# A change to a kernel

A Trainium2 kernel in Tile. Each change is traced through the code before it is run; then its result is given, and at the end why.

## The inputs

From the reference program:

~~~python
D_MODEL = 1024
BATCH = 1
SEQ = 512
DEPTH = 2
N_MIXERS = 2
CHUNK = 64
RMS_EPS = 1e-6
RWKV_HEAD = 64
RWKV_HEADS = D_MODEL // RWKV_HEAD
DECAY_LORA = max(32, int(round(1.8 * D_MODEL ** 0.5 / 32)) * 32)
A_LORA = max(32, int(round(1.8 * D_MODEL ** 0.5 / 32)) * 32)
GATE_LORA = max(32, int(round(0.6 * D_MODEL ** 0.8 / 32)) * 32)
GN_EPS = 64e-5
N_SHIFT_MIX = 6
SGU_BLOCK = 128
D_SGU = D_MODEL
SGU_GROUPS = 8
SGU_GROUP_DIM = D_SGU // SGU_GROUPS
LN_EPS = 1e-5
D_FF = -(-8 * D_MODEL // (3 * 256)) * 256
N_A = (DEPTH + 1) // N_MIXERS + (0 if N_MIXERS == 2 else 0)
N_B = DEPTH // N_MIXERS
kernel_name = "rwkv7_sgu_interleaved_sandwich_trunk"
_drawn_inputs = setup_inputs
def setup_inputs(seed: int = 0) -> dict:
    key = jax.random.key(seed)
    ks = jax.random.split(key, 32)
    D = D_MODEL
    nrm = lambda k, shape, scale: jax.random.normal(k, shape, jnp.float32) * scale
    return {
        "x": nrm(ks[0], (BATCH, SEQ, D), 1.0),
        "norm_gains": 1.0 + nrm(ks[1], (DEPTH, 4, D), 0.1),
        "rwkv_mix": jax.random.uniform(ks[2], (N_A, N_SHIFT_MIX, D), jnp.float32),
        "rwkv_w_rkv": nrm(ks[3], (N_A, 3, D, D), D ** -0.5),
        "rwkv_w0": jax.random.uniform(ks[4], (N_A, D), jnp.float32, -6.5, -1.5),
        "rwkv_w1": nrm(ks[5], (N_A, D, DECAY_LORA), D ** -0.5),
        "rwkv_w2": nrm(ks[6], (N_A, DECAY_LORA, D), 0.5 * DECAY_LORA ** -0.5),
        "rwkv_a0": nrm(ks[7], (N_A, D), 0.1),
        "rwkv_a1": nrm(ks[8], (N_A, D, A_LORA), D ** -0.5),
        "rwkv_a2": nrm(ks[9], (N_A, A_LORA, D), 0.5 * A_LORA ** -0.5),
        "rwkv_g1": nrm(ks[10], (N_A, D, GATE_LORA), D ** -0.5),
        "rwkv_g2": nrm(ks[11], (N_A, GATE_LORA, D), GATE_LORA ** -0.5),
        "rwkv_k_k": 0.85 + nrm(ks[12], (N_A, D), 0.05),
        "rwkv_k_a": 1.0 + nrm(ks[13], (N_A, D), 0.05),
        "rwkv_r_k": -0.04 + nrm(ks[14], (N_A, RWKV_HEADS, RWKV_HEAD), 0.02),
        "rwkv_gn_w": 1.0 + nrm(ks[15], (N_A, D), 0.1),
        "rwkv_gn_b": nrm(ks[16], (N_A, D), 0.02),
        "rwkv_w_o": nrm(ks[17], (N_A, D, D), D ** -0.5),
        "sgu_w_in": nrm(ks[18], (N_B, D, 2 * D_SGU), D ** -0.5),
        "sgu_b_in": nrm(ks[19], (N_B, 2 * D_SGU), 0.02),
        "sgu_ln_w": 1.0 + nrm(ks[20], (N_B, D_SGU), 0.1),
        "sgu_ln_b": nrm(ks[21], (N_B, D_SGU), 0.02),
        "sgu_ws": nrm(ks[22], (N_B, SGU_GROUPS, SGU_BLOCK, SGU_BLOCK), SGU_BLOCK ** -0.5),
        "sgu_bs": 1.0 + nrm(ks[23], (N_B, SGU_GROUPS, SGU_BLOCK), 0.1),
        "sgu_w_out": nrm(ks[24], (N_B, D_SGU, D), D_SGU ** -0.5),
        "ffn_w_gate": nrm(ks[25], (DEPTH, D, D_FF), D ** -0.5),
        "ffn_w_up": nrm(ks[26], (DEPTH, D, D_FF), D ** -0.5),
        "ffn_w_down": nrm(ks[27], (DEPTH, D_FF, D), D_FF ** -0.5),
    }
def setup_inputs(seed=0):
    import zlib
    import numpy as np
    out = dict(_drawn_inputs(seed))
    spreads = {}
    factors = {'rwkv_w1': 3.001,
     'rwkv_w2': 2.974,
     'rwkv_gn_b': 2.967,
     'sgu_b_in': 4.129,
     'sgu_ln_b': 7.808}
    for name, (base, spread) in spreads.items():
        noise = np.random.default_rng([zlib.crc32(name.encode()), seed]).standard_normal(out[name].shape)
        drawn = base * np.exp(spread * noise) if base else spread * noise
        out[name] = __import__('jax').numpy.asarray(drawn.astype(out[name].dtype))
    for name, factor in factors.items():
        out[name] = (out[name] * factor).astype(out[name].dtype)
    return out
~~~

## The kernel

This version passes the check below. Parts that the changes do not touch are left out, as marked.

~~~python
from contextlib import ExitStack
import concourse.bass as bass
import concourse.tile as tile
from concourse import mybir
from concourse.masks import make_identity
F32 = mybir.dt.float32
F32R = mybir.dt.float32r
I32 = mybir.dt.int32
AF = mybir.ActivationFunctionType
ALU = mybir.AluOpType
P = 128
T = 512
D = 1024
KT = D // P
TT = T // P
H2 = 8
C = 64
NC = T // C
DFF = 2816
NJ = DFF // P
RMS_EPS = 1e-6
GN_EPS = 64e-5
LN_EPS = 1e-5
LN_HALF = -0.6931471805599453
BANKS_RWKV = dict(pa=(0,), pl=(1, 2), pt=(3, 4), pb=(5, 6), pe=(0, 7, 3, 4), us=(0,), yp=(7,), mp=(5,), pf=(6,),
                  h0=(1, 3, 5, 7), h1=(2, 4, 0, 6), tr=(1, 2))
BANKS_F0 = dict(tr=(1, 2), gu=(3, 4, 7, 6), R=(3, 4), Q=(5, 0), Z=(7, 6), h0=(1, 2, 4, 0), h1=(3, 5, 7, 6))
BANKS_SGU = dict(tr=(1, 2), pa=(3, 5, 7, 6), h0=(1, 2, 4, 0), h1=(3, 5, 7, 6))
BANKS_F1 = dict(tr=(1, 2), gu=(4, 0, 7, 6), R=(4, 0), Q=(3, 5), Z=(7, 6), h0=(1, 2, 0, 5), h1=(4, 3, 7, 6))
SLOTS = 20
E2 = 7
PLAN = "P0 E0 P1 E1 P2 E2 P3 E3 X0 F0 B0 F1 V0 V1 V2 V3 B1 S0 F2 S1 F3 N0 B2 N1 B3 S2 N2 S3 N3".split()
XV = "xxxessss"
XSLOTS = 13
LAG = 2
PLAIN = (3, 2)
CROSS = (4, 4)
CROSS_ORDER = ("p1p5p62374", "p1p5p62374")
DECAY = 0.5 * 0.6065306597126334
class Norm:
    def __init__(self, trunk, col):
        self.k, self.col = trunk, col
        self.hT, self.xts, self.y = [], [], []
    def step(self, tt, xt):
        k, nc = self.k, self.k.nc
        if not self.hT:
            self.hT = [k.slot([P, 2, T], F32R, "hT") for _ in range(KT)]
        self.xts.append(xt)
        tok = slice(tt * P, (tt + 1) * P)
        gain = lambda kt: k.vec[self.col][:, kt:kt + 1]
        for srcs in k.rows_T(xt, lambda n: k.bank("tr", n)):
            for kt, src in srcs:
                nc.scalar.activation(self.hT[kt][:, 0, tok], src, AF.Copy, scale=gain(kt))
            for kt, src in srcs:
                nc.vector.scalar_tensor_tensor(self.hT[kt][:, 1, tok], src, gain(kt), self.hT[kt][:, 0, tok].bitcast(F32),
                                               op0=ALU.mult, op1=ALU.subtract)
    def finish(self):
        k = self.k
        junk = k.sm.tile([P, D], F32, name="hn", tag="hn", bufs=2)
        for xt in self.xts:
            s = [k.sumsq(xt[:, c:c + 512], junk[:, c:c + 512]) for c in (0, 512)]
            y = k.sm.tile([P, 1], F32, name="y2", tag="y2", bufs=8)
            self.y.append(k.rsqrt1(s[1], k.part(s[0], 1.0 / D, RMS_EPS), 1.0 / D, y))
    def row(self):
        k, nc = self.k, self.k.nc
        t = k.sm.tile([P, D], F32, name="hn", tag="hn", bufs=2)
        yb, dg = t[:, 0:T], t[:, T:2 * T]
        pt = k.bank("tr", "yb")
        for tt in range(TT):
            nc.gpsimd.tensor_scalar(dg[:, tt * P:(tt + 1) * P], k.ident, self.y[tt][:, 0:1], None, op0=ALU.mult)
        nc.tensor.matmul(pt, k.ones, dg, start=True, stop=True)
        nc.scalar.copy(yb, pt)
        return yb
class Quads:
    def __init__(self, trunk, norm, yb):
        self.k, self.norm, self.yb = trunk, norm, yb
        self.b = {}
    def split(self, name, src, tag="x"):
        k = self.k
        hi, lo = (k.slot([P, 4, 256], F32R, "bc", tag) for _ in range(2))
        k.split(hi, lo, src)
        self.b[name] = (hi, lo)
    def raw(self, j, l):
        k, v = self.k, self.k.nc.vector
        tok = slice(256 * l, 256 * l + 256)
        t = k.slot([P, 4, 256], F32, "braw", "x")
        for n in range(4):
            h = self.norm.hT[4 * j + n]
            v.tensor_tensor(t[:, n], h[:, 0, tok].bitcast(F32), h[:, 1, tok].bitcast(F32), op=ALU.add)
        v.tensor_tensor(t, t, self.yb[:, tok].unsqueeze(1).broadcast_to([P, 4, 256]), op=ALU.mult)
        return t
    def first(self):
        self.b11 = self.raw(0, 0)
        self.split(1, self.b11, "s")
        self.b21 = self.raw(1, 0)
        self.split(2, self.b21, "s")
    def second(self):
        k, v = self.k, self.k.nc.vector
        b11, b21, b12 = self.b11, self.b21, self.raw(0, 1)
        t1 = k.slot([P, 4, 256], F32, "tsum", "x")
        v.tensor_tensor(t1, b11, b12, op=ALU.subtract)
        self.split(5, t1, "s")
        b22 = self.raw(1, 1)
        v.tensor_tensor(b12, b22, b12, op=ALU.subtract)
        v.scalar_tensor_tensor(b11, b12, -1.0, b11, op0=ALU.mult, op1=ALU.subtract)
        self.split(6, b11)
        self.split(7, b12)
        self.split(3, b22)
        v.scalar_tensor_tensor(b21, b11, -1.0, b21, op0=ALU.mult, op1=ALU.subtract)
        self.split(4, b21)
class Trunk:
    def __init__(self, ctx, tc, ins, out):
# ... lines 113 to 117 left out
        self.const = ep(tc.tile_pool(name="const", bufs=1))
        self.wp = ep(tc.tile_pool(name="wp", bufs=2))
        self.xp = ep(tc.tile_pool(name="xp", bufs=TT))
        self.f0p = ep(tc.tile_pool(name="f0p", bufs=2))
        self.gp = ep(tc.tile_pool(name="gp", bufs=2))
        self.sm = ep(tc.tile_pool(name="sm", bufs=4))
        self.sp = ep(tc.tile_pool(name="sp", bufs=1))
        self.wx, self.nw = None, 0
        self.side = nc.vector
        self.ps = ep(tc.tile_pool(name="ps", bufs=1, space=bass.MemoryType.PSUM))
        self.tags, self.turn = BANKS_RWKV, {}
        self.ident = self.const.tile([P, P], F32, name="ident")
        make_identity(nc, self.ident)
        self.ones = self.const.tile([P, P], F32, name="ones")
        nc.gpsimd.memset(self.ones, 1.0)
        nc.scalar.activation(self.small("rr"), self.ones[:, 0:1], AF.Sqrt)
    def bank(self, tag, name):
        use = self.tags[tag]
        n = self.turn.get(use, 0)
        self.turn[use] = n + 1
        return self.ps.tile([P, 512], F32, name=name, tag=f"b{use[n % len(use)]}", bufs=1)
    def pa(self, name="pa"):
        return self.bank("pa", name)
    def pb(self, name="pb"):
        return self.bank("pb", name)
    def accs(self, half):
        return [self.bank("h1" if half else "h0", "acc") for _ in range(TT)]
    def slot(self, shape, dt, name, tag="s"):
        if tag == "x":
            return self.sx.tile(shape, dt, name=name, tag="x", bufs=XSLOTS)
        return self.sp.tile(shape, dt, name=name, tag="s", bufs=SLOTS)
    def split(self, hi, lo, src):
        self.nc.scalar.copy(hi, src)
        self.nc.vector.tensor_tensor(lo, src, hi.bitcast(F32), op=ALU.subtract)
    def weight(self, src, pool=False, spare=None):
        nc = self.nc
        shape = [P] + list(src.shape[1:])
        raw = self.wp.tile(shape, F32, name="wraw", tag="wraw", bufs=2)
        nc.sync.dma_start(out=raw, in_=src)
        self.nw += 1
        wp = self.wx if self.wx and self.nw % 2 else self.wp
        if spare:
            hi, lo = (spare(n, shape, F32R) for n in ("whi", "wlo"))
        else:
            hi = wp.tile(shape, F32R, name="whi", tag="whi", bufs=2)
            lo = wp.tile(shape, F32R, name="wlo", tag="wlo", bufs=2)
# ... lines 164 to 166 left out
        else:
            self.split(hi, lo, raw)
        return hi, lo
    def mm3(self, out, lhs, rhs, start, stop, resumed=False):
        def mm(l, r, start, stop):
            self.nc.tensor.matmul(out, l, r, start=start, stop=stop, skip_group_check=resumed)
        mm(lhs[0], rhs[0], start, False)
        mm(lhs[0], rhs[1], False, False)
        mm(lhs[1], rhs[0], False, stop)
    def rsqrt(self, ss, n, scale, eps):
        nc, sm = self.nc, self.sm
        v = nc.vector
        a = sm.tile([P, n], F32, name="nr_a", tag="nr_a")
        v.tensor_scalar(a, ss, scale, eps, op0=ALU.mult, op1=ALU.add)
        h = sm.tile([P, n], I32, name="nr_h", tag="nr_h")
        v.tensor_scalar(h, a.bitcast(I32), 1, None, op0=ALU.arith_shift_right)
        y = sm.tile([P, n], F32, name="nr_y", tag="nr_y")
        v.tensor_scalar(y.bitcast(I32), h, -1.0, float(0x5F3759DF), op0=ALU.mult, op1=ALU.add)
        t = sm.tile([P, n], F32, name="nr_t", tag="nr_t")
# ... lines 186 to 190 left out
    def rsqrtn(self, ss, n, scale, eps):
        sm, v = self.sm, self.nc.vector
        c, r, m = (sm.tile([P, n], F32, name=t, tag=t) for t in ("nr_a", "nr_y", "nr_t"))
        v.tensor_scalar(c, ss, scale, eps, op0=ALU.mult, op1=ALU.add)
        self.nc.scalar.activation(r, c, AF.Sqrt)
        v.reciprocal(r, r)
        v.tensor_tensor(m, r, r, op=ALU.mult)
        v.scalar_tensor_tensor(m, m, -0.5, c, op0=ALU.mult, op1=ALU.mult)
        v.scalar_tensor_tensor(r, m, 1.5, r, op0=ALU.add, op1=ALU.mult)
        return r
    def bcast_row(self, row):
        t = self.gp.tile([P, D], F32, name="gain", tag="gain", bufs=2)
        self.nc.gpsimd.dma_start(out=t, in_=row.partition_broadcast(P))
        return t
    def small(self, name):
        return self.sm.tile([P, 1], F32, name=name, tag=name, bufs=6 if name in ("rc", "rh") else 4)
    def sumsq(self, src, junk):
        s = self.small("ss")
        self.nc.scalar.activation(junk, src, AF.Square, accum_out=s)
        return s
    def part(self, s, scale, eps):
        g = self.side
        c, h = self.small("rc"), self.small("rh")
        g.tensor_scalar(c, s, scale, eps, op0=ALU.mult, op1=ALU.add)
        g.tensor_scalar(h, s, -0.5 * scale, -0.5 * eps, op0=ALU.mult, op1=ALU.add)
        return c, h
    def rsqrt1(self, s, part, scale, y=None):
        nc, v = self.nc, self.nc.vector
        c, h = part
        r, m, t = (self.small(n) for n in ("rr", "rm", "rt"))
        y = self.small("ry") if y is None else y
        nc.scalar.activation(r, s, AF.Sqrt, scale=scale, bias=c[:, 0:1])
        self.side.tensor_scalar(m, s, -0.5 * scale, h[:, 0:1], op0=ALU.mult, op1=ALU.add)
        v.reciprocal(r, r)
        v.scalar_tensor_tensor(t, r, m[:, 0:1], r, op0=ALU.mult, op1=ALU.mult)
        v.scalar_tensor_tensor(y, t, 1.5, r, op0=ALU.add, op1=ALU.mult)
        return y
    def rows_T(self, xt, bank):
        for q in range(2):
            pt = bank("ptr")
            for j in range(4):
                kt = q * 4 + j
                self.nc.tensor.transpose(pt[:, j * P:(j + 1) * P], xt[:, kt * P:(kt + 1) * P], self.ident)
            yield [(q * 4 + j, pt[:, j * P:(j + 1) * P]) for j in range(4)]
    def prenorm(self, col):
        return Norm(self, col)
    def out_proj(self, acts, wrows, nk, row, xts, store=None, tail=3, norm=None, spare=None, mid=None, after=(), begun=None):
# ... lines 238 to 245 left out
        def mms(half, k, tt, w):
            tok = slice(tt * P, (tt + 1) * P)
            hi, lo = acts(k)
            self.mm3(accs[half][tt], (hi[:, tok], lo[:, tok]), w, k == 0, k == nk - 1, u0 > 0)
        def unit(half, u):
            own = spare if half and u < nu - late[1] else None
            with ExitStack() as order:
                for ins in after:
                    order.enter_context(self.tc.issue_after(ins.ins))
                hi, lo = self.weight(wrows(u)[:, :, cols[half]], spare=own)
            return [(2 * u + j, (hi[:, j, :], lo[:, j, :])) for j in range(2)]
        def first(half):
            if not u0:
                accs[half] = self.accs(half)
            for u in range(u0, nu - late[half]):
                for k, w in unit(half, u):
                    for tt in range(TT):
                        mms(half, k, tt, w)
        def post0(tt, junk):
            acc = accs[0][tt]
            s = self.sumsq(acc, junk)
            if tt % 2 == 0:
                f0.append(self.f0p.tile([P, 2, 512], F32, name="f0", tag="f0", bufs=2))
            v.tensor_tensor(f0[-1][:, tt % 2, :], acc, gain[:, cols[0]], op=ALU.mult)
            part.append(self.part(s, 1.0 / D, RMS_EPS))
            if not spare and tt == TT - 1:
                nc.scalar.activation(junk[:, 0:1], part[tt][0], AF.Sqrt)
        def post1(tt, hn):
            acc, lo, hi = accs[1][tt], hn[:, 0:512], hn[:, 512:1024]
            s = self.sumsq(acc, lo)
            v.tensor_tensor(hi, acc, gain[:, cols[1]], op=ALU.mult)
            y = self.rsqrt1(s, part[tt], 1.0 / D)
            for f, c in ((f0[tt // 2][:, tt % 2, :], cols[0]), (hi, cols[1])):
                v.scalar_tensor_tensor(xts[tt][:, c], f, y[:, 0:1], xts[tt][:, c], op0=ALU.mult, op1=ALU.add)
                if store is not None and tt == TT - 1:
                    nc.sync.dma_start(out=store[tt * P:(tt + 1) * P, c], in_=xts[tt][:, c])
            if store is not None and tt < TT - 1:
                nc.sync.dma_start(out=store[tt * P:(tt + 1) * P, :], in_=xts[tt])
        hn_tile = lambda: self.sm.tile([P, D], F32, name="hn", tag="hn", bufs=2)
# ... lines 285 to 307 left out
    def gate_up(self, li):
        return [self.i[n][li].rearrange("(kt p) n -> p kt n", p=P) for n in ("ffn_w_gate", "ffn_w_up")]
    def ffn(self, li, xts, norm, store=None, nxt=None, early=()):
# ... lines 311 to 320 left out
        def quad(n, j, f):
            pool, tag = ((self.wp, "wraw"), (self.f0p, "f0"), (self.gp, "gain"))[loads[0] % 3]
            loads[0] += 1
            t = pool.tile([P, 2, 4, P], F32, name="wq", tag=tag, bufs=2)
            for m, w in enumerate(wgu):
                load = nc.sync.dma_start(out=t[:, m], in_=w[:, 4 * j:4 * j + 4, (2 * n + f) * P:(2 * n + f + 1) * P])
                self.tc.keep_in_program_order(load)
            return t
        def product(ps, name, src, start=False):
            self.nw += 1
            wp = self.wx if self.nw % 2 else self.wp
            hi, lo = (wp.tile([P, 2, 4, P], F32R, name=t, tag=t, bufs=2) for t in ("whi", "wlo"))
            self.split(hi, lo, src)
            bh, bl = b[name]
            for m in range(2):
                for kt in range(4):
                    self.mm3(ps[:, 256 * m:256 * m + 256], (hi[:, m, kt], lo[:, m, kt]), (bh[:, kt], bl[:, kt]),
                             start and m == 0 and kt == 0, m == 1 and kt == 3, True)
        def wsum(x, y, out=None):
            s = self.slot([P, 2, 4, P], F32, "wsum", "x") if out is None else out
            v.tensor_tensor(s, x, y, op=ALU.add)
            return s
        def p1(n):
            o = pairs[n] = dict(act=self.slot([P, 2, T], F32, "act"))
            acts.append(o["act"])
            o["a11"] = quad(n, 0, 0)
            o["R"] = self.bank("R", "R")
            product(o["R"], 1, o["a11"], True)
            if len(seeded) < 2:
                q = self.bank("Q", "Q")
                seeded.append(q)
                bh = b[1][0]
                nc.tensor.matmul(q, bh[:, 0, 0:P], bh[:, 0:2].rearrange("p k t -> p (k t)"), start=True, stop=True)
            o["Q"] = seeded[(n - first) % 2]
            a.copy(o["Q"], o["R"])
        def gate(dst, src, sign=1.0):
            sg = self.fp.tile([P, 256], F32, name="sg", tag="sg", bufs=2)
            a.activation(sg, src[:, g], AF.Silu, scale=sign)
            if sign == 1.0:
                v.tensor_tensor(dst, sg, src[:, u], op=ALU.mult)
            else:
                v.scalar_tensor_tensor(dst, src[:, u], sign, sg, op0=ALU.mult, op1=ALU.mult)
        def p2(n):
            o = pairs[n]
            o["a12"] = quad(n, 1, 0)
            product(o["R"], 2, o["a12"])
            gate(o["act"][:, 0, g], o["R"])
        def p5(n):
            o = pairs[n]
            o["a21"], o["a22"] = quad(n, 0, 1), quad(n, 1, 1)
            o["s"] = wsum(o["a21"], o["a22"])
            o["Z"] = self.bank("Z", "Z")
            product(o["Z"], 5, o["s"], True)
            o["t"] = self.sm.tile([P, 2, T], F32, name="hn", tag="hn", bufs=2)
            a.copy(o["t"][:, 0], o["Z"])
        def p6(n):
            o = pairs[n]
            wsum(o["s"], o["a11"], o["s"])
            product(o["Q"], 6, o["s"])
            a.copy(o["t"][:, 1], o["Q"])
        def p7(n):
            o = pairs[n]
            product(o["Q"], 7, wsum(o["a11"], o["a21"]))
            o["cc"] = self.slot([P, 2, T], F32, "cc")
            v.scalar_tensor_tensor(o["cc"][:, 1], o["Q"], -1.0, o["t"][:, 0], op0=ALU.mult, op1=ALU.subtract)
        def p3(n):
            o = pairs[n]
            wsum(o["s"], o["a12"], o["s"])
            product(o["Z"], 3, o["s"])
            cc = o["cc"]
            v.tensor_tensor(cc[:, 0], o["Z"], o["t"][:, 1], op=ALU.add)
            a.activation(cc[:, :, g], cc[:, :, g], AF.Silu)
            v.tensor_tensor(o["act"][:, :, u], cc[:, :, g], cc[:, :, u], op=ALU.mult)
        def p4(n):
            o = pairs[n]
            product(o["Q"], 4, o["a22"])
            gate(o["act"][:, 1, g], o["Q"], -1.0)
        def plain(n, yb):
            act = self.slot([P, 2, T], F32, "act")
            acts.append(act)
            for f in range(2):
                j = 2 * n + f
# ... lines 403 to 432 left out
        def down(k):
            if k not in halves:
                t = halves[k] = self.slot([P, 2, T], F32R, "actw", "x" if k - 4 * s < XSLOTS - 3 * s else "s")
                self.split(t[:, 0], t[:, 1], acts[k // 2][:, k % 2])
            return halves[k][:, 0], halves[k][:, 1]
        def cross():
            accs = [self.accs(0), self.accs(1)]
            R, V, Z, Q = accs[0][0:2], accs[0][2:4], accs[1][0:2], accs[1][2:4]
# ... lines 441 to 446 left out
            t0, t1 = (self.sm.tile([P, 2, 512], F32, name="hn", tag="hn", bufs=2) for _ in range(2))
            rest = list(range(2 * s, NJ // 2))
            def load(n, half, t=None):
                if t is None:
                    pool, tag = ((self.wp, "wraw"), (self.f0p, "f0"))[loads[0] % 2]
                    loads[0] += 1
                    t = pool.tile([P, 2, 512], F32, name="wc", tag=tag, bufs=2)
                nc.sync.dma_start(out=t, in_=wd[n][:, :, cols[half]])
                return t
            def parts(w):
                self.nw += 1
                wp = self.wx if self.nw % 2 else self.wp
                hi, lo = (wp.tile([P, 2, 512], F32R, name=t, tag=t, bufs=2) for t in ("whi", "wlo"))
                self.split(hi, lo, w)
                return hi, lo
            def product(ps, left, right, start=False):
                for p in near:
                    x, w = left(p), right(p)
                    at = self.slot([P, 2, 2, 256], F32R, "ablk")
                    self.split(at[:, 0], at[:, 1], x)
                    hi, lo = parts(w)
                    for j in range(2):
                        for m in range(2):
                            tok = slice(m * P, (m + 1) * P)
                            self.mm3(ps[m], (at[:, 0, j, tok], at[:, 1, j, tok]), (hi[:, j], lo[:, j]),
                                     start and p == 0 and j == 0, p == s - 1 and j == 1, True)
            def straight():
                n = rest.pop(0)
                hi, lo = parts(load(n, 0))
                for j in range(2):
                    ah, al = down(2 * n + j)
                    for m, q in enumerate(R + V):
                        tok = slice(m * P, (m + 1) * P)
                        self.mm3(q, (ah[:, tok], al[:, tok]), (hi[:, j], lo[:, j]), n == 2 * s and j == 0,
                                 not rest and j == 1, True)
            def q1():
                def w(p):
                    t = load(p, 0)
                    load(p, 1, ta[p])
                    sub(tb[p], ta[p], t)
                    return t
                product(Q, lambda p: act(p, g), w, True)
                for m in range(2):
                    a.copy(t1[:, m], Q[m])
                    v.tensor_tensor(R[m], R[m], t1[:, m], op=ALU.add)
            def q5():
                def x(p):
                    v.tensor_tensor(sums[p][:, 0], act(p, u), act(s + p, u), op=ALU.add)
                    return sums[p][:, 0]
                product(Z, x, lambda p: tb[p], True)
                for m in range(2):
                    a.copy(t0[:, m], Z[m])
            def q6():
                def x(p):
                    sub(sums[p][:, 0], sums[p][:, 0], act(p, g))
                    return sums[p][:, 0]
                def w(p):
                    sub(tb[p], load(s + p, 1), tb[p])
                    return tb[p]
                product(Q, x, w)
                for m in range(2):
                    a.copy(t1[:, m], Q[m])
            def q2():
                def w(p):
                    t = load(s + p, 0)
                    sub(tb[p], t, tb[p])
                    return t
                product(R, lambda p: act(s + p, g), w)
            def q3():
                def x(p):
                    sub(sums[p][:, 0], act(s + p, g), sums[p][:, 0])
                    return sums[p][:, 0]
                def w(p):
                    t = load(s + p, 1)
                    sub(ta[p], t, ta[p])
                    return t
                product(Z, x, w)
                for m in range(2):
                    v.tensor_tensor(Z[m], Z[m], t1[:, m], op=ALU.add)
            def q7():
                def x(p):
                    sub(sums[p][:, 1], act(p, g), act(p, u))
                    return sums[p][:, 1]
                product(Q, x, lambda p: ta[p])
                for m in range(2):
                    a.copy(t1[:, m], Q[m])
                    v.tensor_tensor(Q[m], Q[m], t0[:, m], op=ALU.add)
                    v.tensor_tensor(V[m], V[m], t1[:, m], op=ALU.add)
            def q4():
                product(V, lambda p: act(s + p, u), lambda p: tb[p])
# ... lines 537 to 542 left out
    def load_features(self):
# ... lines 544 to 551 left out
        for n, group in enumerate(groups):
            size = sum(cnt for _, _, cnt in group)
            rows = self.slot([P, D], F32, "frows")[0:size, 0:P]
            vecT = self.const.tile([P, size], F32, name=f"vecT{n}")
            at = 0
            for name, src, cnt in group:
                nc.sync.dma_start(out=rows[at:at + cnt, :], in_=src)
                self.vec[name] = vecT[:, at:at + cnt]
                at += cnt
            turns.append((vecT, rows, size))
        for n in range(8):
            self.vec[f"g{n // 4}{n % 4}"] = self.vec["gains"][:, n * KT:(n + 1) * KT]
        def turn(n):
            vecT, rows, size = turns[n]
            pt = self.bank("pl", "vt")
            nc.tensor.transpose(pt[:, 0:size], rows, self.ident[0:size, 0:size])
            nc.vector.tensor_copy(vecT, pt[:, 0:size])
        turn(0)
        self.features = lambda: turn(1)
    def rwkv(self, x0):
# ... lines 572 to 574 left out
        with ExitStack() as ctx:
            ep = ctx.enter_context
            rp = ep(tc.tile_pool(name="rp", bufs=1))
            dp = ep(tc.tile_pool(name="dp", bufs=1, space=bass.MemoryType.DRAM))
            Vd = dp.tile([T, D], F32, name="Vd")
            sa = [dp.tile([P, 2, NC, 2, C], F32, name="sa") for _ in range(4)]
            sb = [dp.tile([P, 2, NC, 2, C], F32, name="sb") for _ in range(4)]
            od = dp.tile([KT, P, T], F32, name="od")
            def e(name, shape=(P, T), dt=F32):
                return rp.tile(list(shape), dt, name=name, tag="e", bufs=2)
            def el(name, shape=(P, T), dt=F32):
                return rp.tile(list(shape), dt, name=name, tag="el", bufs=2)
            def e2(name, shape=(P, 2, T), dt=F32):
                return rp.tile(list(shape), dt, name=name, tag="e2", bufs=E2)
            def s4(name, shape, dt=F32):
                return self.slot(shape, dt, name)
            def xslot(name, shape, dt=F32):
                return self.xp.tile(shape, dt, name=name, tag="x", bufs=TT)
            def gslot(name, shape):
                return self.gp.tile(shape, F32, name=name, tag="gain", bufs=2)
            rmask = rp.tile([P, NC, C], mybir.dt.bfloat16, name="rmask")
            g.memset(rmask, 1.0)
            g.memset(rmask[:, :, 0:1], 0.0)
            bones = rp.tile([P, P], F32, name="bones")
# ... lines 599 to 601 left out
            lnh = rp.tile([P, 1], F32, name="lnh")
            g.memset(lnh, LN_HALF)
            tiny = rp.tile([P, 2], F32, name="tiny")
            g.memset(tiny[:, 0:1], -1e-24)
            g.memset(tiny[:, 1:2], 1e-24)
            hsel = rp.tile([P, 2], F32, name="hsel")
# ... lines 608 to 610 left out
            id32 = rp.tile([P, 32], F32, name="id32")
# ... lines 612 to 614 left out
            bd = lambda name, shape: rp.tile(shape, F32, name=name, tag="bd", bufs=1)
# ... lines 616 to 637 left out
            halfb = rp.tile([P, 2, KT], F32, name="halfb")
            v.tensor_scalar(halfb[:, 0, :], self.vec["rwkv_w0"], 0.5, None, op0=ALU.mult)
            v.tensor_scalar(halfb[:, 1, :], self.vec["rwkv_a0"], -0.5, None, op0=ALU.mult)
            hka = rp.tile([P, 2, KT], F32, name="hka")
            v.tensor_scalar(hka[:, 0, :], self.vec["rwkv_k_a"], -1.0, None, op0=ALU.mult)
            v.tensor_scalar(hka[:, 1, :], self.vec["rwkv_k_a"], -1.0, 2.0, op0=ALU.mult, op1=ALU.add)
            nkk = rp.tile([P, KT], F32, name="nkk")
# ... lines 645 to 647 left out
            omix = rp.tile([P, 48], F32, name="omix")
# ... lines 649 to 651 left out
            def mixed(c, kt):
                t = e("xs")
                a.activation(t, hk(kt), AF.Copy, scale=omixv(c, kt))
                v.scalar_tensor_tensor(t, hs(kt), mixv(c, kt), t, op0=ALU.mult, op1=ALU.add)
                return t
            def mixed_split(c, where):
                r = []
                for kt in range(KT):
                    t = mixed(c, kt)
                    new = dict(x=xslot, s=s4, e=e2)[where[kt]]
                    s = new("xsp", [P, 2, T], F32R)
                    self.split(s[:, 0, :], s[:, 1, :], t)
                    r.append(s)
                return r
            wrkv = i["rwkv_w_rkv"][0]
# ... lines 667 to 681 left out
            hid = rp.tile([P, 2, T], F32R, name="hid", tag="hid", bufs=1)
            self.split(hid[:, 0, :], hid[:, 1, :], hf)
            def feat_proj(w, xs, p):
                acc = self.bank("pl", "proj")
                hi, lo = self.weight(w.rearrange("(kt p) n -> p kt n", p=P)[:, :, p * P:(p + 1) * P])
                for kt in range(KT):
                    self.mm3(acc, (hi[:, kt, :], lo[:, kt, :]), (xs[kt][:, 0, :], xs[kt][:, 1, :]), kt == 0, kt == KT - 1)
                return acc
            def kr_proj(b):
                o = []
                for w, xs, n in ((wrkv[1], xk, "k"), (wrkv[0], xr, "r")):
                    t = e2(n)
                    for q in q2:
                        a.copy(t[:, q, :], feat_proj(w, xs, 2 * b + q))
                    o.append(t)
                return o
            sg = rp.tile([P, 2, T], F32R, name="sg")
            sgb = rp.tile([96, T], F32R, name="sgb")
            def g_hidden():
# ... lines 701 to 703 left out
                g1s = e2("g1s", (P, KT, 64), F32R)
                self.split(g1s[:, :, 0:32], g1s[:, :, 32:64], g1b)
                accA, accB = self.pb("gA"), self.pb("gB")
                for kt in range(KT):
                    xg = mixed(5, kt)
                    xgs = s4("xgs", [P, 2, T], F32R)
                    self.split(xgs[:, 0, :], xgs[:, 1, :], xg)
                    self.mm3(accA, (g1h[:, kt, :], g1l[:, kt, :]), (xgs[:, 0, :], xgs[:, 1, :]), kt == 0, kt == KT - 1)
                    if kt:
                        mm(accB[0:32], g1s[:, kt, 0:32], xgs[:, 1, :], start=False, stop=False)
                    mm(accB[0:64], g1s[:, kt, :], xgs[:, 0, :], start=kt == 0, stop=kt == KT - 1)
                    if kt == 0:
                        mm(accB[0:32], g1s[:, kt, 0:32], xgs[:, 1, :], start=False, stop=False)
                sgf = el("sgf")
                a.activation(sgf, accA, AF.Tanh, scale=0.5)
                v.tensor_scalar(sgf, sgf, 0.5, 0.5, op0=ALU.mult, op1=ALU.add)
                self.split(sg[:, 0, :], sg[:, 1, :], sgf)
                sb = el("sgbf")
                a.copy(sb[0:32], accB[32:64])
# ... lines 723 to 747 left out
            def small_split(name, src_fn, b):
                raw = rp.tile([P, 2 * P], F32, name=name, tag="ss_raw", bufs=1)
                src_fn(raw, slice(b * 2 * P, (b + 1) * 2 * P))
                hi = rp.tile([P, 2 * P], F32R, name=name + "h", tag="ss_hi", bufs=2)
                lo = rp.tile([P, 2 * P], F32R, name=name + "l", tag="ss_lo", bufs=2)
                self.split(hi, lo, raw)
                return hi, lo
            def load_wa2(raw, cs):
                nc.sync.dma_start(out=raw[0:64], in_=i["rwkv_w2"][0][:, cs])
                nc.sync.dma_start(out=raw[64:128], in_=i["rwkv_a2"][0][:, cs])
            def load_g2(raw, cs):
                nc.sync.dma_start(out=raw, in_=i["rwkv_g2"][0][0:P, cs])
# ... lines 760 to 762 left out
            def early(b, k, r):
                wh, wl = small_split("wa2", load_wa2, b)
                pc = rp.tile([P, 2, NC], F32, name="pc", tag="pc", bufs=4)
                pr = lambda q: 2 * b + q
                fcs = lambda q: slice(q * P, (q + 1) * P)
                if b % 2:
                    tws = bd("tws", [P, 2, 2, T])
                    tw, ta = tws[:, 0], tws[:, 1]
                    room = lambda name: self.sm.tile([P, 2, T], F32, name=name, tag="hn", bufs=2)
                else:
                    tw, ta = (self.f0p.tile([P, 2, T], F32, name=n, tag="f0", bufs=2) for n in ("tw", "ta"))
# ... lines 774 to 821 left out
                BN = rp.tile([P, TT, 2, 2], F32, name="bn", tag="bn", bufs=4)
# ... lines 823 to 831 left out
            def upper(t, base):
                g.affine_select(out=t, in_=t, compare_op=ALU.is_ge, fill=0.0, base=base, pattern=[[0, 4], [1, C]],
                                channel_multiplier=-1)
            inv = []
            def front(b, o):
                MV, ST, BX = {}, {}, {}
# ... lines 838 to 847 left out
                LA = e2("LA", (P, 2, NC, C))
                Dm = self.f0p.tile([P, 2, 528], F32, name="Dm", tag="f0", bufs=2)
# ... lines 850 to 880 left out
            def back(b, o):
                MV, BX, LA, Dm = (o[n] for n in ("MV", "BX", "LA", "Dm"))
                if not inv:
                    inv.append(bd("bdT", [P, 16, 2, C]))
                    g.memset(inv[0], 0.0)
                bdT = inv[0]
                LX = e2("LX", (P, 2, 528))
# ... lines 888 to 896 left out
                for j in range(15):
                    n = 15 - j
                    tm = rp.tile([P, 2, 64], F32, name="tm", tag="tm", bufs=1)
# ... lines 900 to 903 left out
                Dt = rp.tile([P, 16, 2, 32], F32, name="Dt", tag="hid", bufs=1)
                Dn = self.sm.tile([P, 16, 2, 32], F32, name="hn", tag="hn", bufs=2)
# ... lines 906 to 971 left out
            def scan(b, o, then=None):
                MV, pc = o["MV"], o["pc"]
                Y = xslot("Y", [P, TT, 2, P])
                def new_su(c):
                    su = rp.tile([P, 2, 2, C], F32, name="su", tag="su", bufs=4)
                    vv = Vd[c * C:(c + 1) * C, 2 * b * P:2 * b * P + 2 * P].rearrange("t (q h v) -> t q h v", q=2, h=2)
                    for hd in range(2):
                        nc.sync.dma_start(out=su[64 * (1 - hd):64 * (1 - hd) + 64, :, hd, :], in_=vv[:, :, hd, :])
                        if c == 0:
                            g.memset(su[64 * hd:64 * hd + 64, :, hd, :], 0.0)
                    return su
                su = new_su(0)
                for c in range(NC):
                    hh, cc = c // 4, c % 4
                    tt, par = c // 2, c % 2
                    if c < NC - 1:
                        nsu = new_su(c + 1)
                        us = self.bank("us", "us")
                        for q in q2:
                            for hd in range(2):
                                rows = slice(64 * hd, 64 * hd + 64)
                                mm(us[rows, q * C:(q + 1) * C], MV[hh, q][:, cc, 0, hd, :], su[:, q, hd, :], start=True, stop=True)
                        v.tensor_tensor(nsu[0:64, :, 0, :], us[0:64, 0:2 * C].rearrange("p (q v) -> p q v", q=2),
                                        pc[0:64, :, c:c + 1].broadcast_to([64, 2, C]), op=ALU.mult)
                        for q in q2:
                            a.activation(nsu[64:128, q, 1, :], us[64:128, q * C:(q + 1) * C], AF.Copy,
                                         scale=pc[64:128, q, c:c + 1])
                    if par == 0:
                        yp = self.bank("yp", "Yp")
                    yr = slice(64 * par, 64 * par + 64)
                    for q in q2:
                        for hd in range(2):
                            yc = slice(q * P + hd * C, q * P + hd * C + C)
                            mm(yp[yr, yc], MV[hh, q][:, cc, 1, hd, :], su[:, q, hd, :], start=True, stop=True)
                    if par == 1:
                        a.copy(Y[:, tt].rearrange("p q f -> p (q f)"), yp[:, 0:2 * P])
                    if c < NC - 1:
                        su = nsu
                    if then and c == NC // 2 - 1:
                        then(Y)
                return Y
            def group_norm(Y, tts):
# ... lines 1014 to 1017 left out
                mu = self.sm.tile([P, n4], F32, name="mu", tag="mu", bufs=2)
# ... lines 1019 to 1021 left out
                sq = self.sm.tile([P, n4, C], F32, name="hn", tag="hn", bufs=2)
                a.activation(sq.rearrange("p q v -> p (q v)"), yf, AF.Square)
                va = self.sm.tile([P, n4], F32, name="va", tag="va", bufs=2)
                v.tensor_reduce(va, sq, axis=mybir.AxisListType.X, op=ALU.add)
                rs = self.rsqrtn(va, n4, 1.0 / 64, GN_EPS)
                v.tensor_tensor(y4, y4, rs.unsqueeze(2).broadcast_to([P, n4, C]), op=ALU.mult)
            def bonus(b, o):
                fs = slice(b * 2 * P, (b + 1) * 2 * P)
                Vn = self.sm.tile([P, TT, 2, 2, C], F32, name="hn", tag="hn", bufs=2)
                nc.sync.dma_start(out=Vn.rearrange("p t q h v -> p t (q h v)"),
                                  in_=Vd.rearrange("(t p) f -> p t f", p=P)[:, :, fs])
                obs = []
                for q in range(2):
                    v.tensor_tensor(Vn[:, :, q], Vn[:, :, q], o["BN"][:, :, q].unsqueeze(3).broadcast_to([P, TT, 2, C]), op=ALU.mult)
                    vt = self.bank("pf", "vt")
                    for tt in range(TT):
                        nc.tensor.transpose(vt[:, tt * P:(tt + 1) * P], Vn[:, tt, q].rearrange("p h v -> p (h v)"), self.ident)
                    ob = e("ob")
                    a.activation(ob, vt, AF.Identity, bias=fv("rwkv_gn_b", 2 * b + q))
                    obs.append(ob)
                return obs
            def gate_weights(b):
                fs = slice(b * 2 * P, (b + 1) * 2 * P)
                gh, gl = small_split("g2", load_g2, b)
                raw = rp.tile([96, 2 * P], F32, name="g2r", tag="ss_raw", bufs=1)
                for r in (0, 32, 64):
                    nc.sync.dma_start(out=raw[r:r + 32], in_=i["rwkv_g2"][0][P:160, fs])
                gx = rp.tile([96, 2 * P], F32R, name="g2x", tag="g2x", bufs=1)
                a.copy(gx, raw)
                v.tensor_tensor(gx[32:64], raw[32:64], gx[32:64].bitcast(F32), op=ALU.subtract)
                return gh, gl, gx
            def gated(b, Y, q, ob, w, tts):
                tok = slice(tts[0] * P, (tts[-1] + 1) * P)
                n = len(tts) * P
                gh, gl, gx = w
                fc = slice(q * P, (q + 1) * P)
                yt = self.bank("pf", "yt")
                for j, tt in enumerate(tts):
                    nc.tensor.transpose(yt[:, j * P:(j + 1) * P], Y[:, tt, q, :], self.ident)
                v.scalar_tensor_tensor(ob[:, tok], yt[:, 0:n], fv("rwkv_gn_w", 2 * b + q), ob[:, tok], op0=ALU.mult, op1=ALU.add)
                gps = self.bank("pf", "gate")
                self.mm3(gps[:, 0:n], (gh[:, fc], gl[:, fc]), (sg[:, 0, tok], sg[:, 1, tok]), True, False)
                mm(gps[:, 0:n], gx[:, fc], sgb[:, tok], start=False, stop=True)
                v.tensor_tensor(ob[:, tok], gps[:, 0:n], ob[:, tok], op=ALU.mult)
            def finish(b, o, Y):
                tts = (0, 1, 2, 3)
                group_norm(Y, tts)
                w = gate_weights(b)
                for q, ob in enumerate(bonus(b, o)):
                    gated(b, Y, q, ob, w, tts)
                    nc.sync.dma_start(out=od[2 * b + q], in_=ob)
            OB, GW = [], []
            def finish_half(b, o, Y, tts):
                group_norm(Y, tts)
                for q, ob in enumerate(OB):
                    gated(b, Y, q, ob, GW[0], tts)
            g_hidden()
            xk = mixed_split(1, "xxxxssss")
            xr, kr, ops, Y = None, {}, {}, {}
            for n in PLAN:
                f, b = n[0], int(n[1])
                if f == "P":
                    if xr is None:
                        xr = mixed_split(0, "ssssssss")
                    kr[b] = kr_proj(b)
                elif f == "E":
                    ops[b] = early(b, *kr[b])
                elif f == "X":
                    xs = mixed_split(2, XV)
                elif f == "V":
                    v_proj(xs, [b])
                elif f == "F":
                    front(b, ops[b])
                elif f == "B":
                    back(b, ops[b])
                elif f == "S":
                    if b == 3:
                        GW.append(gate_weights(b))
                        OB.extend(bonus(b, ops[b]))
                    Y[b] = scan(b, ops[b], (lambda y: finish_half(b, ops[b], y, (0, 1))) if b == 3 else None)
                elif b == 3:
                    finish_half(b, ops[b], Y[b], (2, 3))
                else:
                    finish(b, ops[b], Y[b])
            oT = {}
            def acts(k):
                if k not in oT:
                    if k < 6 and k % 2 == 0:
                        oraw = s4("oraw", [P, 2, T])
                        nc.sync.dma_start(out=oraw, in_=od[k:k + 2].rearrange("q p t -> p q t"))
                        oT["raw"] = [oraw[:, 0, :], oraw[:, 1, :]]
                    oT[k] = s4("oT", [P, 2, T], F32R)
                    src = OB[k - 6] if k >= 6 else oT["raw"][k % 2]
                    for tok in (slice(0, 256), slice(256, 512)) if k >= 6 else (slice(0, 512),):
                        self.split(oT[k][:, 0, tok], oT[k][:, 1, tok], src[:, tok])
                return oT[k][:, 0, :], oT[k][:, 1, :]
            xts = [self.xp.tile([P, D], F32, name="x", tag="x", bufs=TT) for _ in range(TT)]
            for t in range(TT):
                nc.sync.dma_start(out=xts[t], in_=i["x"][0, t * P:(t + 1) * P, :])
            wo = i["rwkv_w_o"][0].rearrange("(u j p) n -> u p j n", p=P, j=2)
            norm = self.prenorm("g02")
            self.out_proj(acts, lambda u: wo[u], KT, i["norm_gains"][0, 1], xts, norm=norm, spare=e2, after=(ops[3]["merged0"], ops[3]["merged1"]))
            return xts, norm
    def sgu(self, xts, norm, nxt):
        nc, i = self.nc, self.i
        v, a, g = nc.vector, nc.scalar, nc.gpsimd
        mm = nc.tensor.matmul
        w_in = i["sgu_w_in"][0]
        hT = norm.hT
        wsr = self.slot([P, 8, P], F32, "wsr", "x")
        nc.gpsimd.dma_start(out=wsr, in_=i["sgu_ws"][0].rearrange("g i j -> i g j"))
        g.memset(wsr[0:64, :, 64:128], 0.0)
        wsT = self.slot([P, 8, P], F32, "wsT", "x")
        for q in range(2):
            pt = self.pa("wst")
            for j in range(4):
                nc.tensor.transpose(pt[:, j * P:(j + 1) * P], wsr[:, q * 4 + j, :], self.ident)
            a.copy(wsT[:, q * 4:q * 4 + 4, :].rearrange("p g i -> p (g i)"), pt)
        bv = self.bcast_row(i["sgu_b_in"][0, D:2 * D])
        vt = [self.slot([P, D], F32, "vt", "x") for _ in range(TT)]
        sums = [[], []]
        for half in range(2):
            cols = slice(D + half * 512, D + half * 512 + 512)
            hc = slice(half * 512, half * 512 + 512)
            acc = self.accs(1 - half)
            for u in range(4):
                hi, lo = self.weight(w_in.rearrange("(u j p) n -> u p j n", p=P, j=2)[u][:, :, cols])
                for j in range(2):
                    kt = 2 * u + j
                    for tt in range(TT):
                        tok = slice(tt * P, (tt + 1) * P)
                        self.mm3(acc[tt], (hT[kt][:, 0, tok], hT[kt][:, 1, tok]), (hi[:, j, :], lo[:, j, :]),
                                 kt == 0, kt == KT - 1)
            for tt in range(TT):
                v.scalar_tensor_tensor(vt[tt][:, hc], acc[tt], norm.y[tt][:, 0:1], bv[:, hc], op0=ALU.mult, op1=ALU.add)
                s = self.sm.tile([P, 1], F32, name="vs", tag="vs", bufs=8)
                a.activation(vt[tt][:, hc], vt[tt][:, hc], AF.Gelu, accum_out=s)
                sums[half].append(s)
        lw, lb = self.bcast_row(i["sgu_ln_w"][0]), self.bcast_row(i["sgu_ln_b"][0])
        for tt in range(TT):
            mu = self.sm.tile([P, 2], F32, name="lmu", tag="lmu")
            v.tensor_tensor(mu[:, 0:1], sums[0][tt], sums[1][tt], op=ALU.add)
            v.tensor_scalar(mu[:, 1:2], mu[:, 0:1], -1.0 / D, None, op0=ALU.mult)
            junk = self.sm.tile([P, D], F32, name="hn", tag="hn", bufs=2)
# ... lines 1166 to 1174 left out
            acc = self.pa("u")
            for kt in range(KT):
                self.mm3(acc, (hi[:, kt, :], lo[:, kt, :]), (hT[kt][:, 0, :], hT[kt][:, 1, :]), kt == 0, kt == KT - 1)
            u = uT[m // 2][:, m % 2, :]
            v.tensor_tensor(u, acc, yb, op=ALU.mult)
            a.activation(u, u, AF.Gelu, bias=self.vec["b_in"][:, m:m + 1])
        bs = self.bcast_row(i["sgu_bs"][0].rearrange("g i -> (g i)"))
        acts = []
        for m in range(8):
            acc = self.pa("s")
            for tt in range(TT):
                mm(acc[:, tt * P:(tt + 1) * P], vt[tt][:, m * P:(m + 1) * P], wsT[:, m, :], start=True, stop=True)
            t = self.sm.tile([P, T], F32, name="hn", tag="hn", bufs=2)
            v.tensor_tensor(t.rearrange("p (b i) -> p b i", i=P), acc.rearrange("p (b i) -> p b i", i=P),
                            bs[:, m * P:(m + 1) * P].unsqueeze(1).broadcast_to([P, TT, P]), op=ALU.add)
            v.tensor_tensor(t, t, uT[m // 2][:, m % 2, :], op=ALU.mult)
            act = self.slot([P, 2, T], F32R, "act", "x" if m < 3 else "s")
            self.split(act[:, 0, :], act[:, 1, :], t)
            acts.append(act)
        wo = i["sgu_w_out"][0].rearrange("(u j p) n -> u p j n", p=P, j=2)
        firsts = []
        def early():
            for j in range(2):
                firsts.append([self.weight(w[:, :, j * P:(j + 1) * P], spare=lambda n, s, t: self.slot(s, t, n, "x"))
                               for w in self.gate_up(1)])
        self.out_proj(lambda k: (acts[k][:, 0, :], acts[k][:, 1, :]), lambda u: wo[u], KT, i["norm_gains"][1, 1], xts, tail=2, norm=nxt, mid=early)
        return firsts
def build(tc, ins, out):
    with ExitStack() as ctx:
        k = Trunk(ctx, tc, ins, out)
        nc = tc.nc
        xts = [k.xp.tile([P, D], F32, name="x", tag="x", bufs=TT) for t in range(TT)]
        for t in range(TT):
            nc.sync.dma_start(out=xts[t], in_=ins["x"][0, t * P:(t + 1) * P, :])
        k.load_features()
        xts, norm = k.rwkv(xts)
        k.fp = ctx.enter_context(tc.tile_pool(name="fp", bufs=1))
        k.wx = ctx.enter_context(tc.tile_pool(name="wx", bufs=2))
        k.sx = ctx.enter_context(tc.tile_pool(name="sx", bufs=1))
        k.tags = BANKS_F0
        nxt = k.prenorm("g10")
        k.ffn(0, xts, norm, nxt=nxt)
        k.tags = BANKS_SGU
        norm = k.prenorm("g12")
        early = k.sgu(xts, nxt, norm)
        k.tags = BANKS_F1
        k.ffn(1, xts, norm, store=out[0], early=early)
_INS = ["x", "norm_gains", "rwkv_mix", "rwkv_w_rkv", "rwkv_w0", "rwkv_w1", "rwkv_w2", "rwkv_a0", "rwkv_a1", "rwkv_a2",
        "rwkv_g1", "rwkv_g2", "rwkv_k_k", "rwkv_k_a", "rwkv_r_k", "rwkv_gn_w", "rwkv_gn_b", "rwkv_w_o",
        "sgu_w_in", "sgu_b_in", "sgu_ln_w", "sgu_ln_b", "sgu_ws", "sgu_bs", "sgu_w_out",
        "ffn_w_gate", "ffn_w_up", "ffn_w_down"]
_OUTS = [((1, 512, 1024), "float32")]
def kernel(**inputs):
    import numpy as np
    import concourse.bacc as bacc
    from concourse.bass_utils import run_bass_kernel_spmd
    nc = bacc.Bacc("TRN2", target_bir_lowering=False, num_devices=1, dynamic_dma_scratch_size=4096)
    arrays, ins = {}, {}
    for name in _INS:
        arr = np.ascontiguousarray(inputs[name])
        arrays[f"in_{name}_dram"] = arr
        ins[name] = nc.dram_tensor(f"in_{name}_dram", arr.shape, mybir.dt.from_np(arr.dtype), kind="ExternalInput").ap()
    outs = [nc.dram_tensor(f"out_{n}_dram", shape, mybir.dt.from_np(np.dtype(dt)), kind="ExternalOutput").ap()
            for n, (shape, dt) in enumerate(_OUTS)]
    with tile.TileContext(nc, schedule_with_timeline_sim=True) as tc:
        build(tc, ins, outs[0])
    r = run_bass_kernel_spmd(nc, [arrays], core_ids=[0])
    return r.results[0]["out_0_dram"]
~~~

## The check

Each version is built for the chip and then run in the instruction-level simulator with its race detector on. The run must end, and the outputs must be finite and agree with the reference within bounds. A version can fail by a data race, a semaphore race, a deadlock, NaN or inf, wrong values, a read of memory that it has not written, or a refusal by the build. The simulator fills memory that was never written with NaN and refuses most reads of bytes that still belong to an earlier tile. Tile gives a tile its slot at its first write; tiles of one tag take their slots in the order in which the code first writes them, while other ready work may be reordered; a deadlock over slots is found when the kernel is built.

## Change 1, to the kernel above

~~~diff
--- before.py
+++ after.py
@@ -1080,6 +1080,8 @@
             xr, kr, ops, Y = None, {}, {}, {}
             for n in PLAN:
                 f, b = n[0], int(n[1])
+                if n == "S2":
+                    GW.append(gate_weights(3))
                 if f == "P":
                     if xr is None:
                         xr = mixed_split(0, "ssssssss")
@@ -1096,7 +1098,6 @@
                     back(b, ops[b])
                 elif f == "S":
                     if b == 3:
-                        GW.append(gate_weights(b))
                         OB.extend(bonus(b, ops[b]))
                     Y[b] = scan(b, ops[b], (lambda y: finish_half(b, ops[b], y, (0, 1))) if b == 3 else None)
                 elif b == 3:
~~~

### Trace

1. Diff, hunk by hunk.
 - Hunk 1: inside the `PLAN` loop, when `n == "S2"`, `GW.append(gate_weights(3))` is issued before the branch chain. It touches tags `ss_raw` (bufs=1), `ss_hi` and `ss_lo` (bufs=2), `g2x` (bufs=1), and DMAs of `rwkv_g2` for columns 768 to 1023.
 - Hunk 2: `GW.append(gate_weights(b))` is removed from the `S` branch with b == 3. `OB.extend(bonus(b, ops[b]))` stays there.

2. Names and indices. `GW` is set to `[]` before the loop, `S2` occurs once in `PLAN`, and `gate_weights(3)` uses the same `fs` as the old call. `finish_half` reads `GW[0]`, which holds the weights of b = 3. The bytes are the right ones under the right name, so there is no wrong index.

3. Plan order around the move. The tail is `N0 B2 N1 B3 S2 N2 S3 N3`. The old order of `gate_weights` calls was N0 (b=0), N1 (b=1), N2 (b=2), S3 (b=3). The new order is b = 0, 1, 3, 2: the b = 3 call now comes before the call that `finish(2, ...)` makes in `N2`.

4. `ss_raw`, one buffer. Each `raw` is read by the `split` or by the copy and subtraction into `gx`. Within the b=3 call the `raw` of `small_split` is released by its split, and `g2r` by `a.copy(gx, raw)` and the `tensor_tensor` on `gx[32:64]`. These readers need no later phase once their destinations have slots. The tag by itself does not block.

5. `ss_hi` and `ss_lo`, two buffers. The pairs of b = 0 and 1 are finished with after N0 and N1. The b = 3 pair takes one slot and holds it to N3. The b = 2 pair takes the other. Two live pairs fit in two slots; this closes on `bufs=2`.

6. `g2x`, one buffer: `gx = rp.tile([96, 2 * P], F32R, name="g2x", tag="g2x", bufs=1)`. First writes come in code order: gx(0), gx(1), gx(3), gx(2). gx(1) is released when the `gated(1, ...)` matmuls end in N1, so gx(3) gets the slot at S2. gx(2) then needs gx(3) released. The readers of gx(3) outside `gate_weights(3)` are `mm(gps[:, 0:n], gx[:, fc], sgb[:, tok], start=False, stop=True)` in `gated(3, ...)`, called from `finish_half` in the middle of S3 and again in N3. All of these are later in the code than N2.

7. Question: can the scheduler simply run S3 and N3 ahead while gx(2) waits? That would need `gated(3, ...)` to depend on nothing that N2 holds. Its `ob` argument comes from `OB`, written by `bonus(3)` as `ob = e("ob")`, tag `e`, bufs=2. `bonus(2)` in N2 also makes two `ob` tiles, and their first writes, `a.activation(ob, vt, ...)`, precede those of b = 3. Both `e` slots are therefore held by ob(2)[0] and ob(2)[1].

8. When does ob(2)[0] go free? Its last accessors are in `finish`: `gated(b, Y, q, ob, w, tts)`, whose final `v.tensor_tensor(ob[:, tok], gps[:, 0:n], ob[:, tok], op=ALU.mult)` needs the matmul on gx(2), and then the DMA `nc.sync.dma_start(out=od[2 * b + q], in_=ob)`. So ob(2) is released only after gx(2) has been written.

9. The cycle: gx(2)'s write waits for gx(3)'s release; that waits for `gated(3, ...)`; its gate matmul accompanies output bank 6, and its product goes into OB[q]; OB(3)[0]'s first write waits for ob(2)[0]; that waits for `gated(2, ...)`, which needs gx(2). To be exact about the link from gx(3) to OB(3): the matmul reads gx(3), not `ob`. It writes `gps`, from `self.bank("pf", "gate")`, with pf=(6,).

10. Does that refinement break the cycle? Bank 6 is one slot, tag `b6`, bufs=1. gps(2)'s first write, in `mm3`, precedes the `vt` of bonus(3) and gps(3) in the code. gps(2) is released only after the multiplication that follows the gx(2) matmul. So gps(3) cannot take bank 6 until gx(2) exists, and the gx(3) matmul cannot run. The bank alone closes the cycle; the `e` tag closes it too, since `yt` of b = 3 in bank 6 is released by a `scalar_tensor_tensor` writing OB(3).

11. Parts left out (`early`, `back`, `group_norm`) cannot free these slots: the holders and waiters are all in printed lines. The old order had gx(2) released in N2 before gx(3) was written, so there was no cycle.

12. Weighing. No wrong index and no space growth: every tag keeps its buffer count. The inversion on `g2x`, one buffer with the later consumer allocated first, is certain on every schedule, because first writes per tag keep code order. It is met during scheduling, before any simulation. The forecast is a deadlock over slots, found at the build.

Verdict before the run: it deadlocks (chance of passing: 3 in 100).

### Result

The version deadlocked.

~~~text
DeadlockException: Deadlock detected!
Tile g2x_4829 (needed by I-4830, InstTensorCopy from kernel.py::1050) is waiting for a slot of tag 'g2x' (without tag= or offset=, a tile's tag is its name) of pool 'rp' (bufs=1); all of that tag's slots are held by g2x_4675.
Tile x_5095 (needed by I-5099, InstDMACopy from kernel.py::1121) is waiting for a slot of tag 'x' (without tag= or offset=, a tile's tag is its name) of pool 'xp' (bufs=4); all of that tag's slots are held by Y_4678, Y_4894, x_5093, x_5094.
Tile yt_4863 (needed by I-4864, InstMatmult from kernel.py::1060) is waiting for a slot of tag 'b6' of pool 'ps' (bufs=1); all of that tag's slots are held by gate_4856.
Tile wraw_5674 (needed by I-5675, InstDMACopy from kernel.py::156) is waiting for a slot of tag 'wraw' (without tag= or offset=, a tile's tag is its name) of pool 'wp' (bufs=2); all of that tag's slots are held by wraw_5321, wraw_5668.
Tile whi_5323 (needed by I-5325, InstTensorCopy from kernel.py::150) is waiting for a slot of tag 'whi' (without tag= or offset=, a tile's tag is its name) of pool 'wp' (bufs=2); all of that tag's slots are held by whi_5185, whi_5317.
If the tiles on a line above must be live at the same time, raise bufs= for their tag or give some of them another tag.
  line 1240, in kernel: with tile.TileContext(nc, schedule_with_timeline_sim=True) as tc:
~~~

## Trying a fix

Step 6 of the trace found the fault. `g2x_4829` is gx(2), first written by the copy I-4830 at line 1050, and `g2x_4675` is gx(3), holding the single `g2x` slot. The `yt_4863` line, waiting on `gate_4856`, is the bank 6 link of step 10.

~~~diff
--- before.py
+++ after.py
@@ -1047,5 +1047,5 @@
                 for r in (0, 32, 64):
                     nc.sync.dma_start(out=raw[r:r + 32], in_=i["rwkv_g2"][0][P:160, fs])
-                gx = rp.tile([96, 2 * P], F32R, name="g2x", tag="g2x", bufs=1)
+                gx = rp.tile([96, 2 * P], F32R, name="g2x", tag="hid" if b == 3 else "g2x", bufs=1)
                 a.copy(gx, raw)
                 v.tensor_tensor(gx[32:64], raw[32:64], gx[32:64].bitcast(F32), op=ALU.subtract)
~~~

gx(3) moves to the `hid` slot, last printed user `Dt` of B3, so gx(2) needs only gx(1) released. The early call stays at S2. gx(3) takes 1 KiB of a 4 KiB slot, so no space is added; `ss_hi` and `ss_lo` still hold two live pairs. The remaining risk is a left-out line that keeps `Dt` live past B3 or uses `hid` later, which is unlikely. A pass is expected. Chance of passing: 90 in 100.

The patched version passed the check.

The run confirms that a separate slot for batch 3's `gx` removes the deadlock; the patched version was not run on a chip. The patch cures the fault and keeps the whole early call. It trades one wait for another: that `gx` no longer waits for batch 1's `gx`, but must wait until `Dt` of B3 is released. That no left-out line uses `hid` later was a guess; the pass shows only that no such use blocks the build or fails the check.

## Why change 1 failed

The rule that decides the case is that tiles of one tag are first written in code order. It is stated under "The check". A tag with `bufs=1` therefore needs its earlier tile to be released without any help from the later one. Before the change the code order was 0, 1, 2, 3, so batch 2's `gx` could be released by `N2` without batch 3's `gx`.

On a chip. The build stops while the instructions are being ordered, so no program exists and nothing reaches a chip.

The trace in hindsight. The forecast was right, and by the real cause. Steps 6 and 10 decided it, and both hold: the inverted first writes on `g2x`, then bank 6 held by batch 2's gate tile. The pass of the patched version agrees, since it leaves bank 6 and tag `e` alone and only takes batch 3's `gx` off `g2x`.

Step 9 began with a link through `OB` and narrowed it itself; step 10 supplied the missing link. The additional `e` route of steps 7 and 8 appears in no line of the message; the code supports it, but no run isolates it.

To carry over. When an allocation is moved earlier past another user of its tag, list the first writes in the new code order and find which holder each tile must wait for with the tag's `bufs`. Then check whether that holder's last reader needs anything, such as a PSUM bank, that comes free or is written only after the waiting tile's first write.
